# A change to a kernel

A Trainium2 kernel in raw Bass. Each change is traced through the code before it is run; then its result is given, and at the end why.

## The inputs

From the reference program:

~~~python
D_MODEL = 2048
BATCH = 1
SEQ = 256
DEPTH = 1
DEC_BATCH = 1
DEC_SEQ = 256
PAST_LEN = 128
GRID_W = 64
NA_HEADS = 8
NA_HEAD_DIM = 128
NA_WIN_H = 8
NA_WIN_W = 16
MLA_HEADS = 8
Q_LORA = 512
KV_LORA = 512
NOPE_DIM = 128
ROPE_DIM = 64
V_DIM = 128
ROPE_BASE = 10000.0
Q_BLOCK = 128
N_EXPERTS = 16
EC_CAPACITY = 2
EXPERT_FF = 1024
EPS = 1e-6
NA_WIDTH = NA_HEADS * NA_HEAD_DIM
MLA_WIDTH = MLA_HEADS * V_DIM
MIX_WIDTH = NA_WIDTH + MLA_WIDTH
QK_DIM = NOPE_DIM + ROPE_DIM
P_TOTAL = 3 * NA_WIDTH + Q_LORA + KV_LORA + ROPE_DIM
SPLITS = (NA_WIDTH, 2 * NA_WIDTH, 3 * NA_WIDTH, 3 * NA_WIDTH + Q_LORA, 3 * NA_WIDTH + Q_LORA + KV_LORA)
kernel_name = 'hymba_na_mla_expert_choice_encoder'
_drawn_inputs = setup_inputs
def setup_inputs(seed: int = 0) -> dict:
    key = jax.random.key(seed)
    ks = jax.random.split(key, 24)
    f32 = jnp.float32
    L = DEPTH
    def nrm(k, shape, fan_in):
        return jax.random.normal(k, shape, f32) * (fan_in ** -0.5)
    def gain(k, shape):
        return 1.0 + 0.05 * jax.random.normal(k, shape, f32)
    return {
        'x_prompt': jax.random.normal(ks[0], (BATCH, SEQ, D_MODEL), f32),
        'x_sample': jax.random.normal(ks[1], (DEC_BATCH, DEC_SEQ, D_MODEL), f32),
        'norm1_g': gain(ks[2], (L, D_MODEL)),
        'w_in': nrm(ks[3], (L, D_MODEL, P_TOTAL), D_MODEL),
        'na_q_norm': gain(ks[4], (L, NA_HEAD_DIM)),
        'na_k_norm': gain(ks[5], (L, NA_HEAD_DIM)),
        'na_rpb': 0.02 * jax.random.normal(ks[6], (L, NA_HEADS, 2 * NA_WIN_H - 1, 2 * NA_WIN_W - 1), f32),
        'q_a_norm': gain(ks[7], (L, Q_LORA)),
        'w_q_up': nrm(ks[8], (L, Q_LORA, MLA_HEADS * QK_DIM), Q_LORA),
        'kv_a_norm': gain(ks[9], (L, KV_LORA)),
        'w_kv_up': nrm(ks[10], (L, KV_LORA, MLA_HEADS * (NOPE_DIM + V_DIM)), KV_LORA),
        'mla_qn_norm': gain(ks[11], (L, NOPE_DIM)),
        'mla_qr_norm': gain(ks[12], (L, ROPE_DIM)),
        'mla_kn_norm': gain(ks[13], (L, NOPE_DIM)),
        'mla_kr_norm': gain(ks[14], (L, ROPE_DIM)),
        'na_out_norm': gain(ks[15], (L, NA_WIDTH)),
        'mla_out_norm': gain(ks[16], (L, MLA_WIDTH)),
        'w_out': nrm(ks[17], (L, MIX_WIDTH, D_MODEL), MIX_WIDTH),
        'norm2_g': gain(ks[18], (L, D_MODEL)),
        'w_router': nrm(ks[19], (L, D_MODEL, N_EXPERTS), D_MODEL),
        'w_gate': nrm(ks[20], (L, N_EXPERTS, D_MODEL, EXPERT_FF), D_MODEL),
        'w_up': nrm(ks[21], (L, N_EXPERTS, D_MODEL, EXPERT_FF), D_MODEL),
        'w_down': nrm(ks[22], (L, N_EXPERTS, EXPERT_FF, D_MODEL), EXPERT_FF),
    }
def setup_inputs(seed=0):
    import zlib
    import numpy as np
    out = dict(_drawn_inputs(seed))
    spreads = {}
    factors = {'na_rpb': 3.702,
     'mla_qr_norm': 3.684,
     'mla_kr_norm': 3.103,
     'mla_qn_norm': 4.958,
     'mla_kn_norm': 4.629,
     'norm2_g': 2.785}
    for name, (base, spread) in spreads.items():
        noise = np.random.default_rng([zlib.crc32(name.encode()), seed]).standard_normal(out[name].shape)
        drawn = base * np.exp(spread * noise) if base else spread * noise
        out[name] = __import__('jax').numpy.asarray(drawn.astype(out[name].dtype))
    for name, factor in factors.items():
        out[name] = (out[name] * factor).astype(out[name].dtype)
    return out
~~~

## The kernel

This version passes the check below. Parts that the changes do not touch are left out, as marked.

~~~python
from contextlib import ExitStack
import numpy as np
import concourse.bass as bass
from concourse import mybir
F32 = mybir.dt.float32
F32R = mybir.dt.float32r
ALU = mybir.AluOpType
ACT = mybir.ActivationFunctionType
AX = mybir.AxisListType
P = 128
D = 2048
KD = D // P
NREQ, SEQ = 2, 256
NT = NREQ * SEQ // P
GRID_W, WIN_W, RPB_H, RPB_W = 64, 16, 15, 31
HALF = GRID_W // 2
NEAR = HALF + WIN_W // 2
ROWS = SEQ // GRID_W
HEADS = 8
ROPE = 64
NOPE = 128
# ... lines 22 to 26 left out
MLA_SCALE = float(NOPE + ROPE) ** -0.5
OUTSIDE = -1e30
KB = 1024
# ... lines 30 to 38 left out
def hybrid_layer(nc, t_in, outs):
# ... lines 40 to 43 left out
    BASE = 16512
    R0 = BASE
    X0 = R0 + 64 * KB
    Q0 = X0 + 64 * KB
    S0 = Q0 + 48 * KB
    M0 = S0 + 16 * KB
    TOP = [M0]
    def at(name, shape, offset, dt=F32):
        return nc.alloc_sbuf_tensor_at(name, shape, dt, offset=offset)
    def small(name, shape, dt=F32):
        n = 4 * int(np.prod(shape[1:]))
        h = at(name, shape, TOP[0], dt)
        TOP[0] += -(-n // 32) * 32
        return h
# ... lines 58 to 77 left out
    stage_r = at("stage_r", [P, NT, 512], X0 + 16 * KB)
    qnT = at("q_nopeT", [P, HEADS, 512], X0)
# ... lines 80 to 87 stand in the diff
    hid_x = at("h", [P, NT, D], X0 + 32 * KB)
    hT = at("hT", [P, 4, 512], R0 + 24 * KB)
# ... lines 90 to 127 left out
    hsum = ex("hsum", [P, NT])
    rsumx = ex("rsumx", [P, NT])
    rinv = ex("rinv", [P, NT])
    scratch = small("scratch", [P, 2048])
    p_sb = [at(f"probs{i}", [P, 2, SEQ], M0 + 2 * KB * i) for i in range(2)]
    pT_sb = [at(f"probsT{i}", [P, 2, 2, P], M0 + 4 * KB + 2 * KB * i) for i in range(2)]
# ... lines 134 to 136 left out
    rs = small("rs", [P, 32])
    rs2 = small("rs2", [P, NT])
    negmax = small("negmax", [P, 32, 2])
    den = small("den", [P, 32, 2])
    rden = small("rden", [P, 32, 2])
    mla_max = at("mla_max", [P, 16, 2], TOP[0])
    pick1h = small("pick1h", [P, 2, 2, SLOTS])
    aff = small("aff", [P, 2, 2, EXPERTS])
# ... lines 145 to 152 stand in the diff
        ps = ctx.enter_context(nc.psum_tensor("ps", [P, 8, 512], F32))
        def sem(name):
            return ctx.enter_context(nc.semaphore(name))
# ... lines 156 to 165 left out
        xres_landed = [sem(f"xres_landed{i}") for i in range(4)]
# ... lines 167 to 175 left out
        bias_used = sem("bias_used")
        sq_done = sem("sq_done")
        ms_done = sem("ms_done")
        sd_done = sem("sd_done")
        norm_done = sem("norm_done")
# ... lines 181 to 185 left out
        evac_dve = sem("evac_dve")
        turned = sem("turned")
        turn_act = sem("turn_act")
        turn_dve = sem("turn_dve")
        dve_order = sem("dve_order")
        score_done = sem("score_done")
        biased = sem("biased")
        max_done = sem("max_done")
        exp_done = sem("exp_done")
        pT_done = sem("pT_done")
# ... lines 196 to 201 stand in the diff
        tile_taken = sem("tile_taken")
# ... lines 203 to 238 left out
        def cc(name, i=0, n=None):
            a, k = COLS[name]
            return const[:, a + i:a + i + (k if n is None else n)]
        ident = cc("ident")
        chunks = []
        def chunk(kind, weights, cols, act, nk, **kw):
            chunks.append(dict(kind=kind, w=weights, cols=cols, act=act, nk=nk, **kw))
        w_in_v = w_in.rearrange("(k p) n -> p k n", p=P)
        w_out_v = w_out.rearrange("(k p) n -> p k n", p=P)
        q_up_v = w_q_up.rearrange("(k p) (h d) -> p k h d", p=P, h=HEADS)
        kv_up_v = w_kv_up.rearrange("(k p) (h d) -> p k h d", p=P, h=HEADS)
        for n, (dst, gain) in enumerate([(qT, "g_naq"), (kT, "g_nak")]):
# ... lines 251 to 268 left out
        for c in range(2):
            chunk("norm", kv_up_v[:, :, 4 * c:4 * c + 4, 0:NOPE], 512, kvlatT, 4,
                  dst=knT, head=4 * c, gain="g_kn", gsize=P, stage=stage_q)
# ... lines 272 to 278 stand in the diff
            steps = [ch["nk"]] if ch["cols"] == ROPE else [2, 2, 4, 4, 4] if c == 0 else [4] * (ch["nk"] // 4)
# ... lines 280 to 284 left out
        chunk_first = {q["c"]: p for p, q in enumerate(pieces) if q["first"]}
# ... lines 286 to 295 stand in the diff
            if k < 8:
                return tuple(m[:, k, :] for m in mix_na)
            return tuple(m[:, k % 4, :] for m in mix_mla[k // 4 - 2])
# ... lines 299 to 303 left out
        for ch in chunks:
# ... lines 305 to 323 left out
            else:
                ch["turns"] = [turn(4, False, [cols_of(stg, b) for b in range(4)],
# ... lines 326 to 340 stand in the diff
                late = 2 if ch.get("rope") == 0 else 0
                norms.setdefault(p + 1, []).append(c)
                if "rope" in ch:
                    ropes.setdefault(p + 1 + late // 2, []).append(c)
                for n, i in enumerate(ch["turns"]):
# ... lines 346 to 349 left out
                    elif c in (KPE - 1, KPE):
                        after.setdefault(p + 2, []).append(("turn", i))
# ... lines 352 to 358 stand in the diff
        def acts_of(tn):
# ... lines 360 to 376 stand in the diff
        EVAC_A = [sum(0 if q["kind"] == "out" else 2 for q in chunks[:c]) for c in range(NCH + 1)]
        EVAC_D = [sum(4 if q["kind"] == "out" else 0 if q["cols"] == ROPE else 2 for q in chunks[:c])
                  for c in range(NCH + 1)]
        PLAIN = [sum(not q["last"] for q in pieces[:p]) for p in range(NP + 1)]
        def wait_evacuated(eng, c, t):
            ch = chunks[c]
            if ch["cols"] == ROPE:
                eng.wait_ge(evac_act, EVAC_A[c] + (1 if t == 0 else 2))
            elif by_act(ch, t):
                eng.wait_ge(evac_act, EVAC_A[c] + t // 2 + 1)
            else:
                eng.wait_ge(evac_dve, EVAC_D[c] + (t + 1 if ch["kind"] == "out" else t // 2 + 1))
# ... lines 389 to 393 left out
        def wait_turned_out(eng, i):
            if BY_ACT[i]:
                eng.wait_ge(turn_act, BY_ACT[i])
            if BY_DVE[i]:
                eng.wait_ge(turn_dve, BY_DVE[i])
        NU = 2 * HEADS
# ... lines 400 to 403 left out
        norm_index = {"x": 0}
        for ch in chunks[:NA_AFTER + 1]:
# ... lines 406 to 408 left out
        for ch in chunks:
            if ch["kind"] == "norm" and ch["post"] not in norm_index:
# ... lines 411 to 424 stand in the diff
            RAW_COUNT.append((RAW_COUNT[p - 3] if p >= 3 else 0) + 16 * loads)
# ... lines 426 to 442 left out
        def near(i):
            return slice((GRID_W - NEAR) * i, (GRID_W - NEAR) * i + NEAR)
        def on_grid(row):
            return row.rearrange("p (r c) -> p r c", c=GRID_W)
        def half_cols(row, i):
            return on_grid(row)[:, :, HALF * i:HALF * i + HALF]
        def by_half(row, j):
            return row.rearrange("p (i r c) -> p r i c", i=2, c=HALF)[:, 2 * j:2 * j + 2, :, :]
        q_turns = [i for ch in chunks if ch.get("dst") is qT for i in ch["turns"]]
        def na_bank(u):
            return (7, 6)[u] if u < 2 else u % 3
        def probs_bank(u):
            return 7 if u == 0 else (3, 6)[u % 2]
# ... lines 456 to 461 left out
        def _(sp):
# ... lines 463 to 532 left out
            for p, q in enumerate(pieces):
# ... lines 534 to 557 left out
                if p == 3:
                    sp.dma_start(const[:, NFIRST:], t_in["constants"][:, NFIRST:]).then_inc(gains_landed, 16)
                if p == out_first + 2:
                    sp.wait_ge(pv_done, 2 * NU)
# ... lines 562 to 571 stand in the diff
                    wait_piece(sp, NP - 3)
                    load_piece(0, RING + 1)
                    load_piece(0, 0)
                    sp.wait_ge(lo_ready, NP)
# ... lines 576 to 613 left out
        def _(pool):
# ... lines 615 to 638 left out
            pool.wait_ge(bias_cut_high, 2)
# ... lines 640 to 647 stand in the diff
                pool.wait_ge(piece_used, 2 * AHEAD)
                pool.tensor_copy(y[:, t, :], hid_x[:, t, :]).then_inc(y_set, 1)
        @block.scalar
        def _(act):
# ... lines 652 to 686 left out
            def root(index, n):
                act.wait_ge(ms_done, index)
                act.activation(sd[:, 0:n], ms[:, 0:n], ACT.Sqrt).then_inc(sd_done, 1)
            def norm(c):
# ... lines 691 to 697 left out
                act.activation(scratch[:, 0:n].rearrange("p (t n) -> p t n", t=NT), ch["stg"][:, :, 0:ch["cols"]],
                               ACT.Square).then_inc(sq_done, 1)
                root(ROOTS[ch["post"]], n // ch["gsize"])
            def take_turn(i, blocks=None):
# ... lines 702 to 713 stand in the diff
                act.wait_ge(max_done, u + 1)
                if s >= 2:
                    act.wait_ge(pT_done, u - 1)
                for i in range(2):
                    dst = p_sb[u % 2][:, i, :]
                    if from_psum:
                        src = ps[:, u % 3, SEQ * i:SEQ * i + SEQ]
                    else:
                        src, dst = s_na[u % 2][:, i, :, :], on_grid(dst)[:, :, near(i)]
# ... lines 723 to 756 stand in the diff
                    act.wait_ge(x_second, 32)
                    act.wait_ge(x_third, 32)
                for t in range(NT):
                    if NT * i + t:
                        act.wait_ge(sq_done, NT * i + t)
                    act.activation(scratch[:, 0:512], xt[:, t, 512 * i:512 * i + 512], ACT.Square,
                                   accum_out=ssum[0][:, t, i:i + 1]).then_inc(sq_done, 1)
# ... lines 764 to 770 left out
            act.activation(w_hi[0][:, 1, :], raw[0][:, 1, :], ACT.Copy).then_inc(hi_ready, 1)
            split_hi(1)
            take_turn(0, (2, 3))
            for p, q in enumerate(pieces):
# ... lines 775 to 789 stand in the diff
                if q["last"]:
                    evacuate(q["c"])
                for what, i in after.get(p, []):
                    if what == "turn":
                        take_turn(i)
                    elif i == 2:
                        act.wait_ge(router_done, 1)
                        act.activation(lgT[0:64, :], ps[0:64, 6, :], ACT.Copy).then_inc(logitT_act, 1)
                if p <= 3:
                    square_x(p)
                if p == 3:
# ... lines 801 to 813 stand in the diff
                if t < NT - 1:
                    act.wait_ge(tile_turned, t + 1)
                    act.activation(hT[:, t, :], ps[:, (7, 4, 5)[t], :], ACT.Copy).then_inc(tile_taken, 1)
# ... lines 817 to 865 left out
        def _(dve):
            order = [0]
            def then(ins):
                order[0] += 1
                ins.then_inc(dve_order, 1)
                dve.wait_ge(dve_order, order[0])
# ... lines 872 to 879 left out
            def evacuate(c):
                ch = chunks[c]
                if ch.get("freed") is not None:
                    dve.wait_ge(turned, TURNED[ch["freed"] + 1])
                if ch["kind"] == "v":
# ... lines 885 to 900 stand in the diff
                    else:
                        dve.tensor_copy(evac_dst(ch, t), ps[:, t, 0:ch["cols"]]).then_inc(evac_dve, 1)
            def root(index, sums, n, size, out=rs):
                dve.tensor_scalar(ms[:, 0:n], sums, 1.0 / size, EPS, ALU.mult, ALU.add).then_inc(ms_done, 1)
                dve.wait_ge(sd_done, index)
                then(dve.reciprocal(out[:, 0:n], sd[:, 0:n]))
# ... lines 907 to 926 left out
                    last = dve.tensor_tensor(v, v, scratch[:, 512 * t:512 * t + ch["cols"]], ALU.add)
                last.then_inc(norm_done, 1)
            def norm(c):
                ch = chunks[c]
                n = NT * ch["cols"]
                groups, size = n // ch["gsize"], ch["gsize"]
# ... lines 933 to 940 stand in the diff
                ins = dve.tensor_tensor(v, v, rs[:, 0:groups].unsqueeze(2).to_broadcast([P, groups, size]), ALU.mult)
                if "rope" in ch:
                    then(ins)
                else:
                    ins.then_inc(norm_done, 1)
# ... lines 946 to 952 stand in the diff
                        g = 1.0 if tn["gain"] is None else tn["gain"][b]
                        dve.scalar_tensor_tensor(lo, src, g, hi.bitcast(F32), ALU.mult, ALU.subtract)\
                           .then_inc(turn_dve, 1)
                    elif b % 2 == 1:
                        dve.wait_ge(turned, TURNED[i] + b + 1)
                        if tn["gain"] is None:
# ... lines 959 to 968 stand in the diff
                dve.wait_ge(bias_landed[h % 2], 32 * ROWS * (h // 2 + 1))
                if u >= 2:
                    dve.wait_ge(exp_done, 2 * (u - 1))
                biased = s_na[u % 2][:, :, :, :].rearrange("p q r c -> p (q r c)")
                head_bias = bias[h % 2][:, :, :, :].rearrange("p q r c -> p (q r c)")
                dve.scalar_tensor_tensor(biased, ps[:, na_bank(u), 0:2 * ROWS * NEAR], NA_SCALE, head_bias,
                                         ALU.mult, ALU.add).then_inc(bias_used, 1)
# ... lines 976 to 1004 stand in the diff
            dve.tensor_tensor(w_lo[0][:, 0, :], raw[0][:, 0, :], w_hi[0][:, 0, :].bitcast(F32), ALU.subtract)\
# ... lines 1006 to 1012 left out
            for p, q in enumerate(pieces):
# ... lines 1014 to 1022 stand in the diff
                    rope(chunks[c])
# ... lines 1024 to 1032 stand in the diff
                if q["last"]:
# ... lines 1034 to 1042 left out
                if p == 3:
# ... lines 1044 to 1052 left out
                    for n, (g, gs) in enumerate([("g_qr", "g_qr_swap"), ("g_kr", "g_kr_swap")]):
                        for j in range(2):
                            dve.tensor_tensor(rope_tab[n][0][:, j, :], cc("cos", ROPE * j, ROPE), cc(g), ALU.mult)
                            last = dve.tensor_tensor(rope_tab[n][1][:, j, :], cc("sin", ROPE * j, ROPE), cc(gs),
# ... lines 1057 to 1071 stand in the diff
                return a[:, :].unsqueeze(2).to_broadcast([P, NT, EXPERTS])
# ... lines 1073 to 1196 left out
        def _(pe):
            def piece(p):
# ... lines 1199 to 1233 left out
                for k in range(q["nk"]):
                    kk = q["k0"] + k
                    if p == 0 and k == 1:
                        do_turn(0, (2, 3))
                        pe.wait_ge(turn_act, 2)
                        pe.wait_ge(turn_dve, 2)
                        pe.wait_ge(lo_ready, 1)
# ... lines 1241 to 1249 stand in the diff
                            na_scores(1)
# ... lines 1251 to 1276 left out
            def begin(p, t):
                c = pieces[p]["c"]
                i = input_turn(chunks[c], 0, 1)
                pe.wait_ge(turn_act, BY_ACT[i] + 1)
                pe.wait_ge(turn_dve, BY_DVE[i] + 1)
                pe.wait_ge(lo_ready, p + 1)
                a_hi, a_lo = (a[:, P * t:P * t + P] for a in operand(chunks[c], 0))
                pe.matmul(ps[:, t, :], a_hi, w_hi[p % 2][:, 0, :], start=True, stop=False)
                pe.matmul(ps[:, t, :], a_hi, w_lo[p % 2][:, 0, :], start=False, stop=False)
                pe.matmul(ps[:, t, :], a_lo, w_hi[p % 2][:, 0, :], start=False, stop=False)
# ... lines 1287 to 1340 left out
            def do_turn(i, blocks=None):
# ... lines 1342 to 1350 stand in the diff
                    pe.wait_ge(norm_done, NORMED[turn_norm[i]])
                for b in blocks or range(tn["nb"]):
                    for t in range(NT):
                        if i < 4 and b == 0 and t == 0:
                            pe.wait_ge(x_landed[i], 32)
# ... lines 1356 to 1372 stand in the diff
                    wait_turned_out(pe, chunks[NA_AFTER - 2]["turns"][-1] + 1)
# ... lines 1374 to 1384 left out
            def attend(first, q_of, k_of, v, c):
                def scores(u):
                    if not first:
                        na_scores(u)
                        return
                    s = u - first
                    h, g = s // NREQ, s % NREQ
                    if s < 3:
                        for t in range(NT):
                            wait_evacuated(pe, c, t)
                    else:
                        pe.wait_ge(exp_done, 2 * (u - 2))
                    parts = list(zip(q_of(h), k_of(h)))
                    for i in range(2):
                        for n, (qq, kk) in enumerate(parts):
                            a = SEQ * g + P * i
                            mm = pe.matmul(ps[:, u % 3, SEQ * i:SEQ * i + SEQ], qq[:, a:a + P],
# ... lines 1402 to 1408 stand in the diff
                        for i in range(2):
                            mm = pe.transpose(ps[:, probs_bank(u), P * (2 * k + i):P * (2 * k + i) + P],
                                              p_sb[u % 2][:, i, P * k:P * k + P], ident)
                    mm.then_inc(pT_done, 1)
                def values(u):
                    s = u - first
# ... lines 1415 to 1454 stand in the diff
                wait_turned_out(pe, router_turns[2 * n + 1] + 1)
# ... lines 1456 to 1644 left out
    row = (np.arange(SEQ) // GRID_W).astype(np.float32)
# ... lines 1646 to 1676 left out
def kernel(**inputs):
# ... lines 1678 to 1682 left out
    ins = {n: nc.dram_tensor(n, a.shape, mybir.dt.from_np(a.dtype), kind="ExternalInput").ap()
# ... lines 1684 to 1688 left out
~~~

## The check

Each version is built for the chip and then run in the instruction-level simulator with its race detector on. The run must end, and the outputs must be finite and agree with the reference within bounds. A version can fail by a data race, a semaphore race, a deadlock, NaN or inf, wrong values, a read of memory that it has not written, or a refusal by the build. The simulator fills memory that was never written with NaN and refuses most reads of bytes that still belong to an earlier tile.

## Change 1, to the kernel above

~~~diff
--- before.py
+++ after.py
@@ -80,8 +80,9 @@
     knT = at("k_nopeT", [P, HEADS, 512], X0 + 16 * KB)
     v_mla = at("v_mla", [P, NT, 1024], X0 + 32 * KB)
     qpeT = at("q_peT", [P, HEADS, 512], X0 + 48 * KB, F32R)
-    o_na = at("out_na", [P, NT, 1024], S0)
-    o_mla = at("out_mla", [P, NT, 1024], Q0)
+    o_naT = at("out_naT", [P, HEADS, 512], S0)
+    o_mlaT = at("out_mlaT", [P, HEADS, 512], Q0)
+    o_squares = at("out_squares", [P, 512], R0 + 26 * KB)
     mix_na = [at(f"mix_na{i}", [P, 8, 512], Q0 + 16 * KB + 16 * KB * i, F32R) for i in range(2)]
     mix_mla = [[at(f"mix_mla{h}{i}", [P, 4, 512], X0 + 16 * KB * (1 - h) + 8 * KB * i, F32R) for i in range(2)]
                for h in range(2)]
@@ -145,8 +146,9 @@
     code = small("code", [P, 2, 2, EXPERTS])
     hsum_x = small("hsum_x", [P, NT])
     rs_x = small("rs_x", [P, NT])
-    ssum = [small("ssum_x", [P, NT, 4]), small("ssum_na", [P, NT]), small("ssum_mla", [P, NT]),
-            small("ssum_h", [P, NT, 4]), small("ssum_proj", [P, 32])]
+    ones1 = small("ones1", [P, 1])
+    rs_out = [small(f"rs_out{i}", [P, NT]) for i in range(2)]
+    ssum = [small("ssum_x", [P, NT, 4]), small("ssum_h", [P, NT, 4]), small("ssum_proj", [P, 32])]
     assert TOP[0] <= 229344, TOP[0]
     ctx = ExitStack()
     with ctx:
@@ -196,6 +198,11 @@
         pT_ready = sem("pT_ready")
         pv_done = sem("pv_done")
         out_ready = sem("out_ready")
+        rden_ready = sem("rden_ready")
+        probs_scaled = sem("probs_scaled")
+        heads_summed = sem("heads_summed")
+        tokens_summed = sem("tokens_summed")
+        ones_set = sem("ones_set")
         router_done = sem("router_done")
         wr_scaled = sem("wr_scaled")
         tile_turned = sem("tile_turned")
@@ -272,7 +279,11 @@
         chunk("v", kv_up_v[:, :, 4:8, NOPE:256], 512, kvlatT, 4, dst=v_mla, at=512)
         MLA_AFTER = len(chunks) - 1
         for c in range(4):
-            chunk("out", w_out_v[:, :, 512 * c:512 * c + 512], 512, None, KD, at=512 * c)
+            for part in range(2):
+                chunk("out", w_out_v[:, 8 * part:8 * part + 8, 512 * c:512 * c + 512], 512, None, 8, at=512 * c,
+                      n=c, part=part)
+        def out_chunk(n, part=1):
+            return MLA_AFTER + 1 + 2 * n + part
         NCH = len(chunks)
         pieces = []
         for c, ch in enumerate(chunks):
@@ -286,10 +297,12 @@
         chunk_last = {q["c"]: p for p, q in enumerate(pieces) if q["last"]}
         OUT0 = chunk_first[MLA_AFTER + 1]
         turns = []
-        def turn(nb, split, src, dst, gain=None, rows=P, again=None):
+        def turn(nb, split, src, dst, gain=None, rows=P, again=None, turned_already=False):
             turns.append(dict(nb=nb, split=split, src=src, dst=dst, gain=gain, rows=rows, banks=[4, 5, 6, 7],
-                              again=again))
+                              again=again, here=turned_already))
             return len(turns) - 1
+        def turn_src(tn, b):
+            return tn["src"][b] if tn["here"] else ps[0:tn["rows"], tn["banks"][b], :]
         def cols_of(buf, b, w=P):
             return lambda t: buf[:, t, w * b:w * b + w]
         def mix_block(k):
@@ -326,15 +339,14 @@
                                     [ch["dst"][:, ch["head"] + b, :] for b in range(4)],
                                     [cc(ch["gain"], 0, 1) for b in range(4)])]
             last_turn[id(ch["stg"])] = ch["turns"][-1]
-        mix_turns = [turn(4, True, [cols_of((o_na, o_mla)[i // 2], 4 * (i % 2) + b) for b in range(4)],
+        mix_turns = [turn(4, True, [(o_naT, o_mlaT)[i // 2][:, 4 * (i % 2) + b, :] for b in range(4)],
                           [mix_block(4 * i + b) for b in range(4)],
-                          [cc("g_mix", 4 * i + b, 1) for b in range(4)]) for i in range(4)]
+                          [cc("g_mix", 4 * i + b, 1) for b in range(4)], turned_already=True) for i in range(4)]
         router_turns = [turn(2, False, [cols_of(hid_x, 2 * i + b) for b in range(2)],
                              [hT[:, 2 * (i % 2) + b, :] for b in range(2)],
                              None) for i in range(6)]
         norms, ropes, after = {}, {}, {}
         within = {i: [i] for i in range(1, 4)}
-        within.update({OUT0 + i: [mix_turns[i + 1]] for i in range(3)})
         for c, ch in enumerate(chunks):
             p = chunk_last[c]
             if ch["kind"] == "norm":
@@ -352,7 +364,7 @@
                     else:
                         after.setdefault(p + 1 + late, []).append(("turn", i))
         for n in range(3):
-            p = chunk_last[MLA_AFTER + 1 + n]
+            p = chunk_last[out_chunk(n)]
             a, b = router_turns[2 * n:2 * n + 2]
             for k, what in enumerate([("turn", a), ("turn", b), ("logits", n)]):
                 after.setdefault(p + 1 + k, []).append(what)
@@ -360,17 +372,17 @@
             return tn["nb"] if tn["split"] else (tn["nb"] + 1) // 2
         def dves_of(tn):
             return tn["nb"] if tn["split"] else tn["nb"] // 2
-        TURNED = [sum(q["nb"] for q in turns[:i]) for i in range(len(turns) + 1)]
+        TURNED = [sum(0 if q["here"] else q["nb"] for q in turns[:i]) for i in range(len(turns) + 1)]
         BY_ACT = [sum(acts_of(q) for q in turns[:i]) for i in range(len(turns) + 1)]
         BY_DVE = [sum(dves_of(q) for q in turns[:i]) for i in range(len(turns) + 1)]
         lat_turn = {id(ch["dst"]): ch["turns"][0] for ch in chunks if ch["kind"] == "norm" and ch["gsize"] == 512}
         def input_turn(ch, k0, nk):
             if ch["kind"] == "out":
-                return mix_turns[(k0 + nk - 1) // 4]
+                return mix_turns[2 * ch["part"] + (k0 + nk - 1) // 4]
             return (k0 + nk - 1) // 4 if ch["act"] is actT else lat_turn[id(ch["act"])]
         def operand(ch, k):
             if ch["kind"] == "out":
-                return mix_block(k)
+                return mix_block(8 * ch["part"] + k)
             return [a[:, k, :] for a in ch["act"]]
         def by_act(ch, t):
             return ch["kind"] != "out" and t % 2 == 0
@@ -411,14 +423,14 @@
                 norm_index[ch["post"]] = len(norm_index)
         norm_index["mla"] = len(norm_index)
         norm_index["h"] = len(norm_index)
-        ROOTS = {k: i + 1 for k, i in norm_index.items()}
+        ROOTS = {k: i + 1 for i, k in enumerate([k for k in norm_index if k not in ("na", "mla", "h")] +
+                                                ["na", "mla", "h"])}
         SQ, NORMED = [], []
         for key in norm_index:
             rows = isinstance(key, str)
-            SQ.append((SQ[-1] if SQ else 0) + (4 * NT if key in ("x", "h") else NT if rows else 1))
-            NORMED.append((NORMED[-1] if NORMED else 0) + (0 if key == "h" else NT if rows and key != "x" else 1))
+            SQ.append((SQ[-1] if SQ else 0) + (4 * NT if key in ("x", "h") else NREQ if rows else 1))
+            NORMED.append((NORMED[-1] if NORMED else 0) + (0 if key == "h" else 1))
         turn_norm = {i: norm_index[ch["post"]] for ch in chunks if ch["kind"] == "norm" for i in ch["turns"]}
-        turn_norm.update({i: norm_index["na" if n < 2 else "mla"] for n, i in enumerate(mix_turns)})
         RAW_COUNT = []
         for p, q in enumerate(pieces):
             loads = 4 if len(chunks[q["c"]]["w"].shape) == 4 else 1
@@ -562,10 +574,11 @@
                     for i in range(4):
                         load_x_again(i)
                 if p == out_first + 6:
-                    sp.wait_ge(turned, TURNED[mix_turns[1] + 1])
+                    sp.wait_ge(turn_dve, BY_DVE[mix_turns[1] + 1])
                     load_piece(0, 1)
                 if p == out_first + 9:
-                    sp.wait_ge(turned, TURNED[mix_turns[3] + 1])
+                    sp.wait_ge(turn_dve, BY_DVE[mix_turns[3] + 1])
+                    sp.wait_ge(sq_done, SQ[norm_index["mla"]])
                     load_piece(0, RING)
             def load_expert(e):
                 if isinstance(e, int) and e == 0:
@@ -640,8 +653,17 @@
             for b, h in halves:
                 pool.dma_start(cut[h:h + HEADS // 2].rearrange("h r q k -> q (h r) k"),
                                b.rearrange("q h r c -> q (h r) c")).then_inc(bias_saved, 16)
+            def scale_probs(first, cols):
+                for u in range(first, first + NU):
+                    pool.wait_ge(rden_ready, u + 1)
+                    for i in range(2):
+                        v = cols(p_sb[u % 2][:, i, :], i)
+                        pool.tensor_scalar(v, v, rden[:, u, i:i + 1], None, ALU.mult).then_inc(probs_scaled, 1)
+            scale_probs(0, lambda row, i: on_grid(row)[:, :, near(i)])
             pool.wait_ge(bias_used, NU)
+            pool.wait_ge(probs_scaled, 2 * NU)
             pool.memset(kpe_low[ROPE:P, :].bitcast(F32), 0.0).then_inc(rope_padded, 1)
+            scale_probs(NU, lambda row, i: row)
             pool.wait_ge(acc_done, NT * NCH)
             for t in range(NT):
                 wait_evacuated(pool, NCH - 1, t)
@@ -702,12 +724,13 @@
                 tn = turns[i]
                 for b in blocks or range(tn["nb"]):
                     if tn["split"] or b % 2 == 0:
-                        act.wait_ge(turned, TURNED[i] + b + 1)
+                        if not tn["here"]:
+                            act.wait_ge(turned, TURNED[i] + b + 1)
                         dst = tn["dst"][b][0] if tn["split"] else tn["dst"][b]
                         g = 1.0 if tn["gain"] is None else tn["gain"][b]
                         if tn["again"] is not None:
-                            act.activation(tn["again"], ps[0:tn["rows"], tn["banks"][b], :], ACT.Copy, scale=g)
-                        act.activation(dst, ps[0:tn["rows"], tn["banks"][b], :], ACT.Copy, scale=g)\
+                            act.activation(tn["again"], turn_src(tn, b), ACT.Copy, scale=g)
+                        act.activation(dst, turn_src(tn, b), ACT.Copy, scale=g)\
                            .then_inc(turn_act, 1)
             def exponentials(first, s, scale, from_psum):
                 u = first + s
@@ -723,34 +746,38 @@
                     act.activation(dst, src, ACT.Exp, bias=negmax[:, u, i:i + 1],
                                    scale=scale, accum_out=den[:, u, i:i + 1]).then_inc(exp_done, 1)
             def attend(first, scale, from_psum):
-                for s in range(NU + 1):
-                    if s < NU and (first or s >= 2):
-                        exponentials(first, s, scale, from_psum)
-                    if first and s == 1:
-                        take_turn(mix_turns[0])
-                    if s >= 1:
-                        u = first + s - 1
-                        act.wait_ge(pT_done, u + 1)
-                        if s >= 3:
-                            act.wait_ge(pv_done, u - 1)
-                        act.activation(pT_sb[u % 2][:, :, :, :].rearrange("p k q n -> p (k q n)"),
-                                       ps[:, probs_bank(u), :], ACT.Copy).then_inc(pT_ready, 1)
-            def square_outputs(o, key, sums):
-                act.wait_ge(norm_done, NORMED[norm_index[key] - 1])
-                for t in range(NT):
-                    if t:
-                        act.wait_ge(sq_done, SQ[norm_index[key] - 1] + t)
-                    act.activation(scratch[:, 0:1024], o[:, t, :], ACT.Square, accum_out=sums[:, t:t + 1])\
-                       .then_inc(sq_done, 1)
-                root(ROOTS[key], NT)
+                if first:
+                    exponentials(first, 0, scale, from_psum)
+                    exponentials(first, 1, scale, from_psum)
+                for s in range(1, NU + 1):
+                    u = first + s - 1
+                    act.wait_ge(pT_done, u + 1)
+                    if s >= 3:
+                        act.wait_ge(pv_done, u - 1)
+                    act.activation(pT_sb[u % 2][:, :, :, :].rearrange("p k q n -> p (k q n)"),
+                                   ps[:, probs_bank(u), :], ACT.Copy).then_inc(pT_ready, 1)
+                    if s + 1 < NU:
+                        exponentials(first, s + 1, scale, from_psum)
+                    if first and s <= 8:
+                        take_turn(mix_turns[(s - 1) // 4], ((s - 1) % 4,))
+            def square_heads(o, key):
+                for g in range(NREQ):
+                    if g:
+                        act.wait_ge(heads_summed, (1 if key == "na" else NREQ + 1))
+                    else:
+                        act.wait_ge(norm_done, NORMED[norm_index[key] - 1])
+                    act.activation(scratch[:, :].rearrange("p (h n) -> p h n", h=HEADS),
+                                   o[:, :, SEQ * g:SEQ * g + SEQ], ACT.Square).then_inc(sq_done, 1)
             def square_h(n):
                 for t in range(NT):
                     square_h_tile(n, t)
             def square_h_tile(n, t):
-                wait_evacuated(act, MLA_AFTER + 1 + n, t)
+                wait_evacuated(act, out_chunk(n), t)
+                if NT * n + t == 0:
+                    act.wait_ge(norm_done, NORMED[norm_index["mla"]])
                 act.wait_ge(sq_done, SQ[norm_index["h"] - 1] + NT * n + t)
                 act.activation(scratch[:, 0:512], hid_x[:, t, 512 * n:512 * n + 512], ACT.Square,
-                               accum_out=ssum[3][:, t, n:n + 1]).then_inc(sq_done, 1)
+                               accum_out=ssum[1][:, t, n:n + 1]).then_inc(sq_done, 1)
             def square_x(i):
                 act.wait_ge(x_landed[i], 32)
                 if i == 0:
@@ -775,15 +802,20 @@
                 if 1 <= p < NP - 1:
                     split_hi(p + 1)
                 if p == chunk_last[NA_AFTER] + 1:
-                    act.wait_ge(out_ready, 2 * NU)
+                    act.wait_ge(out_ready, NU)
                     act.wait_ge(pv_done, NU)
-                    square_outputs(o_na, "na", ssum[1])
+                    square_heads(o_naT, "na")
                 for c in norms.get(p, []):
                     norm(c)
                 for i in within.get(p, []):
                     take_turn(i)
                 if p == OUT0:
-                    square_outputs(o_mla, "mla", ssum[2])
+                    root(ROOTS["na"], NT)
+                    take_turn(mix_turns[2])
+                    take_turn(mix_turns[3])
+                    square_heads(o_mlaT, "mla")
+                if p == OUT0 + 2:
+                    root(ROOTS["mla"], NT)
                 if q["last"] and q["c"] == NA_AFTER:
                     exponentials(0, 0, 1.0, False)
                     exponentials(0, 1, 1.0, False)
@@ -801,13 +833,13 @@
                     act.wait_ge(gains_landed, 16)
                 if p == 3:
                     root(ROOTS["x"], NT)
-                if p - 1 in chunk_last.values() and q["c"] > MLA_AFTER + 1:
-                    square_h(q["c"] - MLA_AFTER - 2)
+                if q["first"] and q["c"] > MLA_AFTER + 1 and chunks[q["c"]]["part"] == 0:
+                    square_h(chunks[q["c"]]["n"] - 1)
                 if q["last"] and q["c"] == NA_AFTER:
                     attend(0, 1.0, False)
                 if q["last"] and q["c"] == MLA_AFTER:
                     attend(NU, MLA_SCALE, True)
-                    act.wait_ge(out_ready, 4 * NU)
+                    act.wait_ge(out_ready, 2 * NU)
                     act.wait_ge(pv_done, 2 * NU)
             for t in range(NT):
                 square_h_tile(3, t)
@@ -885,16 +917,16 @@
                     dve.wait_ge(bias_saved, 32)
                 if ch["cols"] == ROPE:
                     return
-                i = c - (MLA_AFTER + 1)
                 if ch["kind"] == "out":
-                    dve.wait_ge(xres_landed[i], 32)
+                    dve.wait_ge(xres_landed[ch["n"]], 32)
                 for t in range(NT):
                     if by_act(ch, t):
                         continue
                     dve.wait_ge(acc_done, NT * c + t + 1)
                     if ch["kind"] == "out":
                         h = hid_x[:, t, ch["at"]:ch["at"] + 512]
-                        dve.tensor_tensor(h, ps[:, t, :], h, ALU.add).then_inc(evac_dve, 1)
+                        dve.scalar_tensor_tensor(h, ps[:, t, :], rs_out[ch["part"]][:, t:t + 1], h, ALU.mult, ALU.add)\
+                           .then_inc(evac_dve, 1)
                     elif ch["act"] is actT:
                         dve.tensor_scalar(evac_dst(ch, t), ps[:, t, 0:ch["cols"]], rs_x[:, t:t + 1], None, ALU.mult)\
                            .then_inc(evac_dve, 1)
@@ -933,8 +965,8 @@
                 per = groups // NT
                 dve.wait_ge(sq_done, SQ[norm_index[ch["post"]]])
                 sq = scratch[:, 0:n].rearrange("p (g s) -> p g s", s=size)
-                then(dve.tensor_reduce(ssum[4][:, 0:groups], sq, AX.X, ALU.add))
-                root(ROOTS[ch["post"]], ssum[4][:, 0:groups], groups, size)
+                then(dve.tensor_reduce(ssum[2][:, 0:groups], sq, AX.X, ALU.add))
+                root(ROOTS[ch["post"]], ssum[2][:, 0:groups], groups, size)
                 v = ch["stg"][:, :, 0:ch["cols"]]
                 if ch["cols"] == 512:
                     v = v.rearrange("p t (g s) -> p (t g) s", s=size)
@@ -946,7 +978,7 @@
             def take_turn(i, blocks=None):
                 tn = turns[i]
                 for b in blocks or range(tn["nb"]):
-                    src = ps[0:tn["rows"], tn["banks"][b], :]
+                    src = turn_src(tn, b)
                     if tn["split"]:
                         dve.wait_ge(turn_act, BY_ACT[i] + b + 1)
                         hi, lo = tn["dst"][b]
@@ -959,10 +991,17 @@
                             dve.tensor_copy(tn["dst"][b], src).then_inc(turn_dve, 1)
                         else:
                             dve.tensor_scalar(tn["dst"][b], src, tn["gain"][b], None, ALU.mult).then_inc(turn_dve, 1)
-            def scale_rows(buf, width):
-                for t in range(NT):
-                    dve.tensor_scalar(buf[:, t, 0:width], buf[:, t, 0:width], rs[:, t:t + 1], None, ALU.mult)\
-                       .then_inc(norm_done, 1)
+            def sum_heads(key):
+                for g in range(NREQ):
+                    dve.wait_ge(sq_done, SQ[norm_index[key] - 1] + g + 1)
+                    dve.tensor_reduce(o_squares[:, SEQ * g:SEQ * g + SEQ],
+                                      scratch[:, :].rearrange("p (h n) -> p n h", h=HEADS), AX.X, ALU.add)\
+                       .then_inc(*((heads_summed, 1) if g == 0 else (norm_done, 1)))
+                    if g == 0:
+                        dve.wait_ge(heads_summed, 1 if key == "na" else NREQ)
+            def root_out(key, i):
+                dve.wait_ge(tokens_summed, i + 1)
+                root(ROOTS[key], ps[:, 7, 0:NT], NT, 1024, rs_out[i])
             def biased_max(u):
                 h = u // NREQ
                 dve.wait_ge(score_done, u + 1)
@@ -976,29 +1015,43 @@
                 dve.wait_ge(bias_used, u + 1)
                 dve.tensor_reduce(negmax[:, u, :], biased.rearrange("p (q n) -> p q n", q=2), AX.X,
                                   ALU.max, negate=True).then_inc(max_done, 1)
-            def attend(first, o, na):
-                for s in range(NU + 2):
-                    if s < NU and na and s >= 2:
+            def score_max(first, s):
+                u = first + s
+                dve.wait_ge(score_done, u + 1)
+                then(dve.tensor_reduce(mla_max[:, s, :], ps[:, u % 3, :].rearrange("p (q n) -> p q n", q=2),
+                                       AX.X, ALU.max))
+                dve.tensor_scalar(negmax[:, u, :], mla_max[:, s, :], -MLA_SCALE, None, ALU.mult)\
+                   .then_inc(max_done, 1)
+            def invert(u):
+                dve.wait_ge(exp_done, 2 * u + 2)
+                dve.reciprocal(rden[:, u, :], den[:, u, :]).then_inc(rden_ready, 1)
+            def attend(first, o):
+                def maxima(s):
+                    if first:
+                        score_max(first, s)
+                    else:
                         biased_max(s)
-                    if s < NU and not na:
-                        u = first + s
-                        dve.wait_ge(score_done, u + 1)
-                        if not na:
-                            then(dve.tensor_reduce(mla_max[:, s, :], ps[:, u % 3, :].rearrange("p (q n) -> p q n", q=2),
-                                                   AX.X, ALU.max))
-                            dve.tensor_scalar(negmax[:, u, :], mla_max[:, s, :], -MLA_SCALE, None, ALU.mult)\
-                               .then_inc(max_done, 1)
-                    if first and s == 1:
-                        take_turn(mix_turns[0])
-                    if s >= 2:
-                        u = first + s - 2
-                        h, g = (s - 2) // NREQ, (s - 2) % NREQ
-                        dve.wait_ge(exp_done, 2 * u + 2)
-                        then(dve.reciprocal(rden[:, u, :], den[:, u, :]))
+                for s in range(0 if first else 2, 3):
+                    maxima(s)
+                for s in range(NU + 1):
+                    if s == 0:
+                        invert(first)
+                    if s + 1 < NU:
+                        invert(first + s + 1)
+                    if s + 3 < NU:
+                        maxima(s + 3)
+                    if s >= 1:
+                        u = first + s - 1
+                        h, g = (s - 1) // NREQ, (s - 1) % NREQ
                         dve.wait_ge(pv_done, u + 1)
-                        for i in range(2):
-                            dve.tensor_scalar(o[:, 2 * g + i, P * h:P * h + P], ps[:, 4 + u % 2, P * i:P * i + P],
-                                              rden[:, u, i:i + 1], None, ALU.mult).then_inc(out_ready, 1)
+                        src, dst = ps[:, 4 + u % 2, 0:SEQ], o[:, h, SEQ * g:SEQ * g + SEQ]
+                        if not first:
+                            src = src.rearrange("p (i r c) -> p i r c", i=2, c=HALF)
+                            dst = dst.rearrange("p (r i c) -> p i r c", i=2, c=HALF)
+                        dve.tensor_copy(dst, src).then_inc(out_ready, 1)
+                    if first and 1 <= s <= 8:
+                        take_turn(mix_turns[(s - 1) // 4], ((s - 1) % 4,))
+            dve.memset(ones1[:, :], 1.0).then_inc(ones_set, 1)
             dve.wait_ge(const_landed, 16)
             take_turn(0, (0,))
             dve.wait_ge(first_hi, 1)
@@ -1014,9 +1067,7 @@
                 if 1 <= p < NP - 1:
                     split_lo(p + 1)
                 if p == chunk_last[NA_AFTER] + 1:
-                    dve.wait_ge(sq_done, SQ[norm_index["na"]])
-                    root(ROOTS["na"], ssum[1][:, :], NT, 1024)
-                    scale_rows(o_na, 1024)
+                    sum_heads("na")
                 for c in norms.get(p, []):
                     norm(c)
                 for c in ropes.get(p, []):
@@ -1024,9 +1075,12 @@
                 for i in within.get(p, []):
                     take_turn(i)
                 if p == OUT0:
-                    dve.wait_ge(sq_done, SQ[norm_index["mla"]])
-                    root(ROOTS["mla"], ssum[2][:, :], NT, 1024)
-                    scale_rows(o_mla, 1024)
+                    root_out("na", 0)
+                    take_turn(mix_turns[2])
+                    take_turn(mix_turns[3])
+                    sum_heads("mla")
+                if p == OUT0 + 2:
+                    root_out("mla", 1)
                 if q["last"] and q["c"] == NA_AFTER:
                     biased_max(0)
                     biased_max(1)
@@ -1057,15 +1111,15 @@
                                                      ALU.mult)
                     then(last)
                 if q["last"] and q["c"] == NA_AFTER:
-                    attend(0, o_na, True)
+                    attend(0, o_naT)
                 if q["last"] and q["c"] == MLA_AFTER:
-                    attend(NU, o_mla, False)
+                    attend(NU, o_mlaT)
             for b in range(2):
                 dve.wait_ge(tile_turned, NT + b)
                 dve.tensor_copy(hT[:, NT - 1, SEQ * b:SEQ * b + SEQ], ps[:, (7, 4)[b], SEQ * b:SEQ * b + SEQ])\
                    .then_inc(tile_taken_dve, 1)
             dve.wait_ge(sq_done, SQ[norm_index["h"]])
-            then(dve.tensor_reduce(hsum[:, :], ssum[3][:, :, :], AX.X, ALU.add))
+            then(dve.tensor_reduce(hsum[:, :], ssum[1][:, :, :], AX.X, ALU.add))
             root(ROOTS["h"], hsum[:, :], NT, D, rs2)
             dve.wait_ge(folded, 2)
             def per_token(a):
@@ -1241,9 +1295,11 @@
                     if stepwise and k:
                         pe.wait_ge(turn_act, BY_ACT[i] + k + 1)
                         pe.wait_ge(turn_dve, BY_DVE[i] + k + 1)
-                    if k == (1 if p == OUT0 else q["nk"] - 1):
+                    if k == q["nk"] - 1:
                         for i in within.get(p, []):
                             do_turn(i)
+                    if k == 1 and p in (OUT0, OUT0 + 2):
+                        sum_tokens((p - OUT0) // 2)
                     if k == q["nk"] - 1:
                         if p == chunk_last[NA_AFTER]:
                             na_scores(0)
@@ -1342,9 +1398,7 @@
                 tn = turns[i]
                 wait_turned_out(pe, i)
                 if i == chunks[NA_AFTER + 1]["turns"][0]:
-                    pe.wait_ge(out_ready, 2 * NU)
-                if i == mix_turns[1]:
-                    pe.wait_ge(out_ready, 4 * NU)
+                    pe.wait_ge(out_ready, NU)
                 if i == chunks[KPE - 1]["turns"][0]:
                     pe.wait_ge(evac_act, EVAC_A[KPE] + 2)
                 if i in turn_norm:
@@ -1356,17 +1410,23 @@
                         if i == 0 and b in (1, 2) and t == 0:
                             pe.wait_ge((x_second, x_third)[b - 1], 32)
                         if i in router_turns and b == 0:
-                            wait_evacuated(pe, MLA_AFTER + 1 + (i - router_turns[0]) // 2, t)
-                        if i in mix_turns[:2]:
-                            mm = pe.transpose(half_cols(ps[:, tn["banks"][b], SEQ * (t // 2):SEQ * (t // 2) + SEQ], t % 2),
-                                              tn["src"][b](t), ident)
-                        elif i in q_turns:
+                            wait_evacuated(pe, out_chunk((i - router_turns[0]) // 2), t)
+                        if i in q_turns:
                             mm = pe.transpose(by_half(ps[:, tn["banks"][b], SEQ * (t // 2):SEQ * (t // 2) + SEQ], t % 2),
                                               tn["src"][b](t), ident)
                         else:
                             mm = pe.transpose(ps[0:tn["rows"], tn["banks"][b], P * t:P * t + P], tn["src"][b](t),
                                               ident)
                     mm.then_inc(turned, 1)
+            def sum_tokens(i):
+                if i == 0:
+                    pe.wait_ge(ones_set, 1)
+                else:
+                    pe.wait_ge(ms_done, ROOTS["na"])
+                pe.wait_ge(norm_done, NORMED[norm_index[("na", "mla")[i]]])
+                for t in range(NT):
+                    mm = pe.matmul(ps[:, 7, t:t + 1], o_squares[:, P * t:P * t + P], ones1[:, :], start=True, stop=True)
+                mm.then_inc(tokens_summed, 1)
             def na_scores(u):
                 h, g = u // NREQ, u % NREQ
                 if u == 0:
@@ -1402,7 +1462,7 @@
                                            kk[:, SEQ * g:SEQ * g + SEQ], start=n == 0, stop=n == len(parts) - 1)
                     mm.then_inc(score_done, 1)
                 def turn_probs(u):
-                    pe.wait_ge(exp_done, 2 * u + 2)
+                    pe.wait_ge(probs_scaled, 2 * u + 2)
                     if u - first >= 2:
                         pe.wait_ge(pT_ready, u - 1)
                     for k in range(2):
@@ -1415,40 +1475,28 @@
                     h, g = s // NREQ, s % NREQ
                     pe.wait_ge(pT_ready, u + 1)
                     if s >= 2:
-                        pe.wait_ge(out_ready, 2 * (u - 1))
-                    for i in range(2):
-                        for k in range(2):
-                            mm = pe.matmul(ps[:, 4 + u % 2, P * i:P * i + P], pT_sb[u % 2][:, k, i, :],
-                                           v[:, 2 * g + k, P * h:P * h + P], start=k == 0, stop=k == 1)
+                        pe.wait_ge(out_ready, u - 1)
+                    for k in range(2):
+                        mm = pe.matmul(ps[:, 4 + u % 2, 0:SEQ], v[:, 2 * g + k, P * h:P * h + P],
+                                       pT_sb[u % 2][:, k, :, :].rearrange("p q n -> p (q n)"),
+                                       start=k == 0, stop=k == 1)
                     mm.then_inc(pv_done, 1)
-                if first:
-                    scores(first)
-                    scores(first + 1)
-                    scores(first + 2)
-                    do_turn(mix_turns[0])
-                    turn_probs(first)
-                    scores(first + 3)
-                    wait_turned_out(pe, mix_turns[0] + 1)
-                    turn_probs(first + 1)
-                else:
-                    turn_probs(0)
-                    turn_probs(1)
-                    scores(2)
-                    scores(3)
-                values(first)
-                for s in range(2, NU + 1):
-                    if s + 2 < NU:
-                        scores(first + s + 2)
-                    if s >= NU - 1:
-                        for t in ((2, 0) if first else (1, 2)) if s < NU else ((1,) if first else (0,)):
-                            if first:
-                                pe.wait_ge(exp_done, 2 * {2: 30, 0: 31, 1: 32}[t])
-                            else:
-                                pe.wait_ge(bias_used, {1: 14, 2: 15, 0: 16}[t])
-                            begin(chunk_last[c] + 1, t)
+                for s in range(0 if first else 2, 3):
+                    scores(first + s)
+                for s in range(NU + 1):
+                    if s + 3 < NU:
+                        scores(first + s + 3)
+                    if s >= NU - 2:
+                        t = ((2, 0, 1) if first else (1, 2, 0))[s - (NU - 2)]
+                        if first:
+                            pe.wait_ge(exp_done, 2 * {2: 30, 0: 31, 1: 32}[t])
+                        else:
+                            pe.wait_ge(bias_used, {1: 14, 2: 15, 0: 16}[t])
+                        begin(chunk_last[c] + 1, t)
                     if s < NU:
                         turn_probs(first + s)
-                    values(first + s - 1)
+                    if s >= 1:
+                        values(first + s - 1)
             begun = {chunk_last[c] + 1: (0, 1, 2) for c in (NA_AFTER, MLA_AFTER)}
             wr = cc("wr").rearrange("p (k e) -> p k e", k=KD)
             def router_products(n):
~~~

### Trace

1. The diff, in order.
   - `o_na`/`o_mla` become `o_naT` at S0 and `o_mlaT` at Q0 (each [P,8,512], 16 KiB). `o_squares` (2 KiB) is placed at R0+26K.
   - Smalls: `ones1` and `rs_out` x2 are added. The `ssum` list shrinks and is renumbered.
   - New semaphores: `rden_ready`, `probs_scaled`, `heads_summed`, `tokens_summed`, `ones_set`.
   - Each "out" chunk is split into two parts of 8 k-blocks. `out_chunk(n)` is added.
   - Mix turns take `turned_already` sources; `TURNED`, `input_turn`, `operand` and `within` follow.
   - `ROOTS` is reordered. `SQ` adds NREQ=2 for na and mla, and `NORMED` adds 1.
   - SP waits use `turn_dve` and `sq_done`.
   - Pool scales the probabilities.
   - ACT: new `attend` order, `square_heads`, late roots.
   - DVE: two-part evacuation with `rs_out`, `sum_heads`, `root_out`, `invert`, new `attend`.
   - PE: `sum_tokens` in bank 7, waits on `probs_scaled`, values as one [P,256] product per k.

2. Space. The additions are `ones1` and two `rs_out`, each padded to 32 bytes (96). Two `[P, NT]` entries of `ssum`, 32 bytes each, go away. Net growth is 32 bytes. The full total cannot be formed from the printed lines; the growth is small.

3. Is the probability pipeline ordered? `invert(u)` waits `exp_done` 2u+2, then increments `rden_ready`. Pool waits `rden_ready` u+1, scales `p_sb[u % 2]` and gives two increments. PE `turn_probs(u)` waits `probs_scaled` 2u+2. For u=0 that is 2, for u=15 it is 32, for u=31 it is 64; Pool gives 2 per unit over 32 units. Reuse by ACT: exponentials of u=2 wait `pT_done` 1, which follows the scaling of unit 0. Pool touches only SBUF operands (`p_sb`, `rden`), so the Trainium skill's rule that GpSimd cannot access PSUM is kept. This closes.

4. Can the NA attend loop lock? PE at s=0 issues scores(3), turn_probs(0); at s=1 scores(4), turn_probs(1), values(0). DVE at s=0 inverts 0 and 1 and takes maxima(3). Maxima(3) waits `exp_done` 4, met by the two exponentials ACT issued before `attend`. ACT at s=1 waits `pT_done` 1, copies, then does exponentials(2), which wait `max_done` 3 from maxima(2), issued before the loop. DVE at s=1 inverts 2, waits `exp_done` 6, fed by ACT's s=1. A middle trip s=7: DVE inverts 8, which ACT's exponentials(8) feed in its own s=7 after `pT_done` 7 (unit 6). The last trip s=16 has DVE wait `pv_done` 16 and PE run values(15). `out_ready` totals 16 per attend, matching the waits for NU and 2 * NU. No cycle.

5. Is the transposed output arithmetic right? `values` uses v as stationary and `pT` as moving, with 256 columns, giving the output as V-dimension by query. DVE copies to `o[:, h, SEQ*g:...]`, un-permuting the halves for NA only. `mix_turns` then scale by `g_mix` per partition. The token norm is deferred to `rs_out` at evacuation, which is linear in each part. Consistent.

6. Mix turns 0 and 1 during the MLA attend: ACT handles blocks at s=1..8 and DVE follows on `turn_act`. ACT waited `out_ready` NU earlier, so `o_naT` is complete. What else lives in the upper halves of `mix_na` is in left-out lines; nothing printed conflicts.

7. The late roots. ACT at OUT0 runs `root(ROOTS["na"])` and DVE at OUT0 runs `root_out("na", 0)` first. DVE waits `tokens_summed` 1. PE gives it at k==1 of piece OUT0, after `ones_set` 1 and `NORMED` of na. That norm increment comes from `sum_heads("na")` at g=1, one piece after NA. The reordered `ROOTS` places na after all chunk norms, matching this execution order.

8. `heads_summed` for na. ACT g=0 squares into `scratch`, `sq_done` +1. DVE g=0 reduces, `heads_summed` becomes 1. ACT g=1 waits `(1 if key == "na" else NREQ + 1)` = 1, met; squares. DVE g=1 reduces and increments `norm_done`, by `(heads_summed, 1) if g == 0 else (norm_done, 1)`. So na leaves `heads_summed` at 1, not 2.

9. `heads_summed` for mla. ACT g=0 waits `norm_done`, squares, `sq_done` +1. DVE g=0 reduces and raises `heads_summed` from 1 to 2. DVE's own wait is `1 if key == "na" else NREQ` = 2, met. ACT g=1 waits `NREQ + 1` = 3. Does anything else raise it? The semaphore is created by this diff, so unchanged left-out lines cannot name it, and the only increment in the diff is that g == 0 branch, executed once per key. The total is 2. ACT's wait for 3 is never met.

10. What hangs behind it. DVE at g=1 waits `sq_done` at `SQ[norm_index["mla"] - 1] + 2`, which needs ACT's second square. `norm_done` for mla never arrives, so PE stops in `sum_tokens(1)` at OUT0+2. ACT also owns the high splits of later weight pieces. No engine can release ACT, on any schedule.

11. Could something fail earlier? `sum_tokens(0)` writes `ps[:, 7, 0:4]`; the printed use of bank 7 before it is by turns and unit 0 of NA, both drained by PE's waits. `scratch` shares bytes with `p_sb`/`pT_sb`, but ACT waits `pv_done` NU or 2 * NU before squaring. `o_squares` lies inside `hT` (R0+24K to 32K); `hT` is first written by router turns after OUT0+4, beyond the hang and after `sum_tokens(1)`. Other tenants of R0+26K are in left-out lines. `ones1` is a plain fp32 operand and one output column per matmul fits a bank. No earlier fault shows.

12. Weighing. The one certain fault is the count of 3 against a total of 2, met in piece OUT0 on every schedule. The residual risk is an unseen overlap at R0+26K or Q0+24K racing earlier. The forecast is a deadlock, with ACT stuck at the second MLA square.

Verdict before the run: it deadlocks (chance of passing: 3 in 100).

### Result

The version deadlocked.

~~~text
DeadlockException: Deadlock detected!
simulate(): machine quiescent with 8 timeline(s) still parked — deadlock:
  The program has branches, so an instruction said to be still to come may never run.
  Core 0: ACT is stuck at I-1342 (Activation, kernel.py:769): heads_summed (Sem154) is 2 and must be >= 3. Everything found on this core that adds to it has run; DVE I-2334 (TensorReduce, kernel.py:997) is the last in program order.
  Core 0: DVE is stuck at I-2337 (TensorReduce, kernel.py:997): sq_done (Sem130) is 31 and must be >= 32. ACT I-1342 (Activation, kernel.py:769) would add 1, but ACT is stuck at it; 16 more instructions would add to it.
  Core 0: PL is stuck at I-653 (EventSemaphore, just before kernel.py:671): acc_done (Sem137) is 68 and must be >= 96. PE I-6034 (Matmult, kernel.py:1321) would add 1, but comes 93 instructions after I-5935, where PE is stuck; 27 more instructions would add to it.
  Core 0: PE is stuck at I-5935 (EventSemaphore, just before kernel.py:1319): w_lo_ready (Sem135) is 43 and must be >= 44. DVE I-2339 (TensorTensor, kernel.py:911) would add 1, but comes 1 instruction after I-2337, where DVE is stuck; 13 more instructions would add to it.
  Core 0: SP is stuck at I-358 (DMACopy, kernel.py:560): w_lo_ready (Sem135) is 43 and must be >= 44. DVE I-2339 (TensorTensor, kernel.py:911) would add 1, but comes 1 instruction after I-2337, where DVE is stuck; 13 more instructions would add to it.
~~~

## Trying a fix

Step 9 found it: ACT I-1342 needs `heads_summed` 3, but both increments have run and left it at 2. DVE I-2337 consequently holds `sq_done` at 31, short of 32. The ACT wait must name `NREQ`, the count that DVE's own wait already uses.

~~~diff
--- before.py
+++ after.py
@@ -764,5 +764,5 @@
                 for g in range(NREQ):
                     if g:
-                        act.wait_ge(heads_summed, (1 if key == "na" else NREQ + 1))
+                        act.wait_ge(heads_summed, (1 if key == "na" else NREQ))
                     else:
                         act.wait_ge(norm_done, NORMED[norm_index[key] - 1])
~~~

A count of 2 is reached only after DVE's first MLA reduction has read `scratch`, so ACT's second square is both released and ordered. The remaining path looks closed: `sum_tokens(1)` waits for the na root, and evacuation of part 1 follows the mla root on DVE. No space changes. The risk is a later overlap or SP reload in left-out lines that the deadlock hid, for example around `o_squares` or the expert slots. Chance of passing: 85 in 100.

The patched version passed the check.

The run confirms that the wait for 2 releases ACT and that the rest of the program then ends with outputs in bounds; the patched version was not run on a chip. The try is wrong that DVE I-2337 holds `sq_done` at 31: DVE only waits there for 32, and ACT, stuck at I-1342, is what withholds the next increment. The patch cures the fault and gives up no overlap and no part of the change, since ACT still waits for DVE's read of `scratch`. That the forecast's feared overlaps did not show clears them only for the simulator.

## Why change 1 failed

A wait above the sum of all increments never ends; the code's single `g == 0` increment per key and the message both give that sum. A chip would hang too: the Trainium skill's page on debugging hangs lists unsatisfiable semaphore waits as a cause. Before the change `square_outputs` took its sums by `accum_out`, so no DVE read of `scratch` had to be awaited between its squares and ACT's own `sq_done` ordered the rewrites.

The trace in hindsight. Steps 8 and 9 decided it by counting the increments of each key.

Step 10 is false where it says "PE stops in `sum_tokens(1)` at OUT0+2". PE is parked on `w_lo_ready` 44, at 43, because DVE never splits that piece's low part; a stop in `sum_tokens(1)` would be a wait on `ms_done` or `norm_done`.

Steps 6 and 11 left the tenants of the `mix_na` upper halves and of R0+26K open, on left-out lines. The patched version keeps those placements and passed, which settles them for the simulator only.

To carry over. When a handshake semaphore is reused for a second key, total its increments up to each wait, counting only the branch that really increments it. Here the other loop trip signals `norm_done`, so a threshold built from `NREQ` trips per key is one too high.
